# A change to a kernel

A Trainium2 kernel in raw Bass. Each change is traced through the code before it is run; then its result is given, and at the end why.

## The inputs

From the reference program:

~~~python
D_MODEL = 1024
BATCH = 1
SEQ = 256
DEPTH = 1
EPS = 1e-6
CHUNK = 64
GLA_HEADS = 4
GLA_DK = 128
GLA_DV = 256
GLA_QK = GLA_HEADS * GLA_DK
GLA_V = GLA_HEADS * GLA_DV
GLA_GATE_RANK = 16
GLA_GATE_TEMP = 16.0
RET_HEADS = 4
RET_DK = 256
RET_DV = 512
RET_QK = RET_HEADS * RET_DK
RET_V = RET_HEADS * RET_DV
ROPE_BASE = 10000.0
IN_SPLITS = (GLA_QK, GLA_QK, GLA_V, GLA_V, GLA_GATE_RANK, RET_QK, RET_QK, RET_V, RET_V, D_MODEL, D_MODEL)
D_IN = sum(IN_SPLITS)
N_GROUPS = 4
EXPERTS_PER_GROUP = 8
N_EXPERTS = N_GROUPS * EXPERTS_PER_GROUP
TOP_K_IN_GROUP = 2
EXPERT_HIDDEN = 512
EXPERT_BLOCK = 128
DEPTH_2 = 2
N_MIXERS = 2
N_HGRN_LAYERS = (DEPTH_2 + 1) // 2
N_MLA_LAYERS = DEPTH_2 // 2
RMS_EPS = 1e-6
HGRN_EXPAND = 128
HGRN_HEADS = D_MODEL // HGRN_EXPAND
HGRN_VDIM = D_MODEL // HGRN_HEADS
HGRN_CHUNK = 64
MLA_HEADS = D_MODEL // 128
MLA_NOPE = 128
MLA_ROPE = 64
MLA_QK_HEAD = MLA_NOPE + MLA_ROPE
MLA_V_HEAD = 128
MLA_Q_LORA = D_MODEL // 4
ROPE_THETA = 10000.0
def setup_inputs(seed=0):
    out = dict(first_inputs(seed))
    for name, value in second_inputs(seed + 1).items():
        if name != "x":
            out[name + "_2"] = value
    return out
def setup_inputs(seed=0):
    import zlib
    import numpy as np
    out = dict(_drawn_inputs(seed))
    spreads = {}
    factors = {'gla_norm_w': 2.866,
     'router_group_b': 2.753,
     'router_expert_b': 3.168,
     'norm_mix_2': 3.07,
     'norm_ffn_2': 2.961,
     'hgrn_out_norm_2': 4.305,
     'mla_q_a_norm_2': 8.0,
     'mla_kv_a_norm_2': 8.0,
     'mla_q_norm_2': 8.0,
     'mla_k_norm_2': 8.0,
     'ffn_conv_b_2': 5.889}
    for name, (base, spread) in spreads.items():
        noise = np.random.default_rng([zlib.crc32(name.encode()), seed]).standard_normal(out[name].shape)
        drawn = base * np.exp(spread * noise) if base else spread * noise
        out[name] = __import__('jax').numpy.asarray(drawn.astype(out[name].dtype))
    for name, factor in factors.items():
        out[name] = (out[name] * factor).astype(out[name].dtype)
    return out
~~~

## The kernel

This version passes the check below. Parts that the changes do not touch are left out, as marked.

~~~python
from contextlib import ExitStack
import numpy as np
import concourse.bass as bass
from concourse import mybir
F32 = mybir.dt.float32
F32R = mybir.dt.float32r
I32 = mybir.dt.int32
U32 = mybir.dt.uint32
U8 = mybir.dt.uint8
ALU = mybir.AluOpType
ACT = mybir.ActivationFunctionType
AX = mybir.AxisListType
P = 128
T = 256
D = 1024
EPS = 1e-6
# ... lines 17 to 24 left out
FT = 22
# ... lines 26 to 45 left out
    def inc(self, *key, by=1):
        self.n += by
        self.value[key] = self.n
        return self.sem, by
    def mark(self, *key):
        self.value[key] = self.n
    def got(self, *key):
        return self.sem, self.value.get(key)
class Engine:
    def __init__(self, engine):
        self.engine, self.passed = engine, {}
    def wait_ge(self, sem, value):
        if self.passed.get(sem.name, 0) < value:
            self.passed[sem.name] = value
            self.engine.wait_ge(sem, value)
# ... lines 61 to 76 left out
        self.tensor_reduce, self.reciprocal, self.memset = engine.tensor_reduce, engine.reciprocal, engine.memset
# ... lines 78 to 95 left out
    def wait_ge(self, sem, value):
        pass
    def then_inc(self, sem, value):
        return self
# ... lines 100 to 104 left out
        self.ap, self.taken = ap, []
# ... lines 106 to 120 left out
        before, fallback, after = build(quiet, quiet, quiet, quiet, quiet)
# ... lines 122 to 127 left out
        before, fallback, after = build(*engines)
# ... lines 129 to 137 left out
def layout(nc, io, out, new, banks_ps):
# ... lines 139 to 154 left out
    H = fixed.new([P, 2, D], F32, "H")
    xh_at = fixed.place
    XH, XL = fixed.new([P, 8, T], F32R, "XH"), fixed.new([P, 8, T], F32R, "XL")
# ... lines 158 to 164 left out
    st, epst, warmed, lbt = fixed.new([P, 64], F32, "st"), fixed.new([P, 1], F32, "eps"), fixed.new([P, 1], F32, "warmed"), fixed.new([P, 4, 8], F32, "lbt")
# ... lines 166 to 173 left out
    def PR(name, i, n=1):
        return prm[:, PCOL[name] + i:PCOL[name] + i + n]
    ident = C("ident")
# ... lines 177 to 254 left out
    def hi_of(u):
        x, y = units[u][1].shape[1], units[u][1].shape[2]
        return hi[slot_of(u)][:, 0:x * y].rearrange("p (x y) -> p x y", y=y)
    def lo_of(u):
        x, y = units[u][1].shape[1], units[u][1].shape[2]
        return lo[slot_of(u)][:, 0:x * y].rearrange("p (x y) -> p x y", y=y)
# ... lines 261 to 368 left out
    xs5 = at(oh_at, [P, 2, D], F32, "xs5")
    cc, cn = at(oh_at + 8192, [P, 2, 512], F32, "cc"), at(oh_at + 12288, [P, 2, 512], F32, "cn")
    kr, krot = m.new([P, 2, 64]), m.new([P, 2, 64])
    CH, CL = m.new([P, 4, T], F32R), m.new([P, 4, T], F32R)
    qn = at(m.place, [P, 8, T], F32, "qn")
    Kt, Qt, Vt = m.new([P, 2, 8, 192]), m.new([P, 2, 8, 192]), m.new([P, 2, 8, P])
# ... lines 375 to 378 left out
    junk, cs2 = [m.new([P, 256]) for _ in range(4)], m.new([P, 16])
    ms, ss, rr = m.new([P, 48]), m.new([P, 2, 2, 8]), m.new([P, 2, 2, 8])
    RAW = [new(f"raw{i}_landed") for i in range(2)]
    WH, WL, WU = new("w_hi_made"), new("w_lo_made"), new("w_unit_used")
# ... lines 383 to 385 left out
    NORM = Trio(new, "norm")
    MIX, GLA, RET, ANG, LB = (Trio(new, n) for n in ("mix", "gla", "ret", "angles", "lower_bound"))
    ROUTE, MOE, FALL = Trio(new, "route"), Trio(new, "experts"), Trio(new, "fallback")
# ... lines 389 to 391 left out
    FF, ML = [Trio(new, f"ffn{l}") for l in range(2)], Trio(new, "mla")
    LAST = Trio(new, "last_norm")
    def build(pe, dve, act, sp, pool):
        bank = [Bank(b) for b in banks_ps]
        b_ = [b.ap for b in bank]
# ... lines 397 to 407 left out
        def act_split(upto):
            while at_hi[0] < min(upto, len(units)):
                u = at_hi[0]
                at_hi[0] += 1
                t, v = units[u]
                act.wait_ge(*RAW[t % 2].got(t))
                if u >= N1 + 6 or 4 <= u < N1:
                    act.wait_ge(*WU.got(u - (4 if u < N1 else 6)))
                elif u >= N1 + 4:
                    act.wait_ge(*MOE.pe.got("dn", NE - 1, 1))
                elif u >= N1:
                    act.wait_ge(*MOE.pe.got(*w_used(slot_end[W_HI[(u - N1) // 2]])))
                act.activation(hi_of(u), v, ACT.Copy).then_inc(*WH.inc(u))
        def dve_split(upto):
            while at_lo[0] < min(upto, len(units)):
                u = at_lo[0]
                at_lo[0] += 1
                t, v = units[u]
                dve.wait_ge(*RAW[t % 2].got(t))
                dve.wait_ge(*WH.got(u))
                if N1 <= u < N1 + 4:
                    dve.wait_ge(*MOE.pe.got(*w_used(slot_end[W_LO[(u - N1) // 2]])))
                dve.tensor_tensor(lo_of(u), v, hi_of(u), ALU.subtract).then_inc(*WL.inc(u))
        def act_tile(u, n, ahead, sides=(), half=False):
# ... lines 432 to 436 left out
        def dve_tile(u, n, ahead, sides=(), half=False):
# ... lines 438 to 442 left out
        def act_wide(u, ahead, sides=()):
            act_split(u + 2 + ahead)
            step(*sides)
            step(*sides)
        def dve_wide(u, ahead, sides=()):
            dve_split(u + 2 + ahead)
            step(*sides)
            step(*sides)
        def re_unit(t, i):
            return 2 * (t - i % 2) + 1 + i % 2
        def three(dst, wh, wl, xh, xl, weights_move, start, stop):
            if weights_move:
                first, second, third = (xh, wh), (xl, wh), (xh, wl)
            else:
                first, second, third = (wh, xh), (wh, xl), (wl, xh)
            pe.matmul(dst, first[0], first[1], start=start, stop=False)
            pe.matmul(dst, second[0], second[1], start=False, stop=False)
            return pe.matmul(dst, third[0], third[1], start=False, stop=stop)
        def pe_tile(u, n, b, kt, xh, xl, ready, taken, sides=(), half=False):
# ... lines 462 to 477 left out
        def pe_wide(u, b, kt, n, xh, xl, ready, taken, sides=()):
            for s, key in bank[b].taken:
                pe.wait_ge(*s.got(*key))
            hk = kt // 2
            for t in range(2):
                for k in range(kt):
                    uu = u + k // hk
                    pe.wait_ge(*WH.got(uu))
                    pe.wait_ge(*WL.got(uu))
                    for s, key in ready(k):
                        pe.wait_ge(*s.got(*key))
                    done = three(b_[b][:, t * n:(t + 1) * n], hi_of(uu)[:, k % hk, :], lo_of(uu)[:, k % hk, :],
                                 xh[:, k, t * P:(t + 1) * P], xl[:, k, t * P:(t + 1) * P], True, k == 0, k == kt - 1)
                    if t == 1 and k == hk - 1:
                        done.then_inc(*WU.inc(u))
                if t == 1:
                    done.then_inc(*WU.inc(u + 1))
                step(*sides)
            bank[b].taken = taken
# ... lines 497 to 503 left out
        def act_norm(i, xs, wname, w0, after, between=None):
            S = NORM
            for s, key in after:
                act.wait_ge(*s.got(*key))
            act.activation(xs[:, 0, :], H[:, 0, :], ACT.Square, accum_out=st[:, 16:17]).then_inc(*S.act.inc(i, "sq"))
            act.wait_ge(*S.act.got(i, "sq"))
            act.wait_ge(*S.dve.got(i, "sq"))
            act.wait_ge(*EPSV.got("eps"))
            act.activation(st[:, 32:34], st[:, 16:18], ACT.Sqrt, bias=epst[:, 0:1], scale=1.0 / D).then_inc(*S.act.inc(i, "root"))
            act.wait_ge(*S.dve.got(i, "rstd"))
            act_norm_out(i, xs, H, wname, w0, between)
# ... lines 515 to 527 left out
        def dve_norm(i, xs, wname, w0, after, between=None):
            S = NORM
            for s, key in after:
                dve.wait_ge(*s.got(*key))
            dve.scalar_tensor_tensor(xs[:, 1, :], H[:, 1, :], 1.0, H[:, 1, :], ALU.mult, ALU.mult,
                                     accum_out=st[:, 17:18]).then_inc(*S.dve.inc(i, "sq"))
            dve.wait_ge(*S.act.got(i, "root"))
            dve.reciprocal(st[:, 0:2], st[:, 32:34]).then_inc(*S.dve.inc(i, "rstd"))
            dve.wait_ge(*S.dve.got(i, "rstd"))
            dve_norm_out(i, xs, H, wname, w0, between)
# ... lines 538 to 551 left out
        def pe_norm(i, xs):
            pe.wait_ge(*LD["cst"].got())
            for kk in range(0, 8, 2):
                b = bank[kk // 2]
                for s, key in b.taken:
                    pe.wait_ge(*s.got(*key))
                pe.wait_ge(*NORM.dve.got(i, "x", kk // 2))
                pe.wait_ge(*NORM.act.got(i, "x", kk // 2))
                for j in range(2):
                    for t in range(2):
                        k = kk + j
                        done = pe.transpose(b.ap[:, j * T + t * P:j * T + t * P + P], xs[:, t, k * P:(k + 1) * P], ident)
                done.then_inc(*NORM.pe.inc(i, "t", kk))
                b.taken = [(NORM.act, (i, "h", kk + 1)), (NORM.dve, (i, "l", kk + 1))]
# ... lines 566 to 595 left out
        def act_piece(i, p, wname, w0):
            act.wait_ge(*NORM.pe.got(i, "t", 2 * p))
            for j in range(2):
                k = 2 * p + j
                act.activation(XH[:, k, :], b_[4 + p][:, j * T:(j + 1) * T], ACT.Copy,
                               scale=PR(wname, w0 + k)).then_inc(*NORM.act.inc(i, "h", k))
# ... lines 602 to 626 left out
        def normed(i):
            return lambda k: [(NORM.act, (i, "h", k)), (NORM.dve, (i, "l", k))]
# ... lines 629 to 785 left out
        def act_rstd(X, n, src, sq, width, row, b, after, hold=()):
# ... lines 787 to 841 left out
        def act_gla():
# ... lines 843 to 845 left out
            for hp in range(2):
                act.wait_ge(*X.pe.got("gate", hp))
                for j in range(2):
                    h = 2 * hp + j
                    act.activation(gE[:, h * T:(h + 1) * T], b_[4 + hp][:, j * T:(j + 1) * T], ACT.Abs,
                                   bias=PR("gk_bias", h)).then_inc(*X.act.inc("abs", h))
# ... lines 852 to 1143 left out
        def act_mixer():
# ... lines 1145 to 1150 left out
            def keep(t, dst, func, name, i, scale=1.0):
                act.wait_ge(*WU.got(2 * t))
                act.activation(dst[:, 2 * i:2 * i + 2, :], b_[t % 4][:, :].rearrange("p (j n) -> p j n", j=2), func,
                               scale=scale).then_inc(*MIX.act.inc(name, i))
# ... lines 1155 to 1172 left out
            for i in range(8):
                act_wide(2 * t - 1, 2, sides)
                act.wait_ge(*WU.got(2 * t))
                for t_ in range(2):
                    act.activation(rv[:, t_, 256 * i:256 * i + 256], b_[t % 4][:, t_ * 256:t_ * 256 + 256], ACT.Copy,
                                   accum_out=vm[:, t_, i:i + 1]).then_inc(*MIX.act.inc("rv", i, t_))
# ... lines 1179 to 1210 left out
        def dve_mixer():
# ... lines 1212 to 1273 left out
            for i in range(4):
# ... lines 1275 to 1277 left out
                for c in range(256 // n):
                    hs = H[:, :, 256 * i + n * c:256 * i + n * c + n]
# ... lines 1280 to 1332 left out
        def act_squares(i, blocks):
            act.wait_ge(*MIX.dve.got("H", i))
            for t in blocks:
                act.activation(squared[:, 2 * i + t, :], H[:, t, 256 * i:256 * i + 256], ACT.Square,
                               accum_out=st[:, 40 + 4 * t + i:41 + 4 * t + i]).then_inc(*ROUTE.act.inc("sq", i, t))
# ... lines 1338 to 1340 left out
        def act_route():
            R = ROUTE.act
# ... lines 1343 to 1349 left out
            for q in range(2):
                for t in range(2):
                    part = slice(512 * q, 512 * q + 512)
                    act.activation(uP[:, t, part].rearrange("t (four p) -> t four p", four=4),
                                   H[:, t, part].rearrange("t (p four) -> t four p", four=4), ACT.Copy,
                                   scale=st[:, t:t + 1]).then_inc(*R.inc("uP", q, t))
# ... lines 1356 to 1369 left out
        def dve_route():
            R = ROUTE.dve
            dve.wait_ge(*R.got("g8"))
            dve.wait_ge(*MIX.dve.got("H", 3))
            dve.scalar_tensor_tensor(squared7[:, :], H[:, 1, 768:1024], 1.0, H[:, 1, 768:1024], ALU.mult, ALU.mult,
                                     accum_out=st[:, 47:48]).then_inc(*R.inc("sq"))
            dve.wait_ge(*R.got("sq"))
            dve.wait_ge(*ROUTE.act.got("sq", 3, 0))
            dve.tensor_reduce(st[:, 48:50], st[:, 40:48].rearrange("p (t i) -> p t i", t=2), AX.X, ALU.add).then_inc(*R.inc("sum"))
# ... lines 1379 to 1458 left out
        def act_gather(r, half):
# ... lines 1460 to 1462 left out
            for j in range(4):
                d = 4 * half + j
                act.activation(xg[r % 2][:, d, :], b_[x_bank[r, half]][:, 64 * j:64 * j + 64], ACT.Copy,
                               scale=PR("norm_ffn_x", d)).then_inc(*MOE.act.inc("x", r, d))
# ... lines 1467 to 1590 left out
        def dve_experts():
# ... lines 1592 to 1615 left out
            def combine(p_, last=None):
                for t_ in range(2):
                    for j in range(2):
                        n = 2 * t_ + j
                        hs = H[:, t_, 512 * j:512 * j + 512]
# ... lines 1621 to 1623 left out
                        dve.tensor_tensor(hs, hs, b_[c_bank(p_, n)][:, :], ALU.add).then_inc(*M.dve.inc("H", p_, n))
# ... lines 1625 to 1651 left out
        def sp_fallback():
            F = FALL
# ... lines 1654 to 1668 left out
        def pe_fallback():
            F = FALL
# ... lines 1671 to 1702 left out
        def act_fallback():
            F = FALL
# ... lines 1705 to 1719 left out
        def dve_fallback():
            F = FALL
# ... lines 1722 to 1725 left out
            for e in range(NE):
# ... lines 1727 to 1731 left out
                for n in range(4):
                    hs = H[:, n // 2, n % 2 * 512:n % 2 * 512 + 512]
# ... lines 1734 to 1739 left out
        def act_last_norm():
            S = LAST
            act_split(N1 + 1)
            def squares(x, src, t, j, col):
                act.activation(xs3[:, t, 512 * j:512 * j + 512], src[:, t, 512 * j:512 * j + 512], ACT.Square,
                               accum_out=st[:, col:col + 1]).then_inc(*S.act.inc(x, t, j))
# ... lines 1746 to 1759 left out
            dve.tensor_scalar(st[:, 26:28], st[:, 24:26], EPS / D, EPS * EPS, ALU.mult, ALU.add).then_inc(*S.dve.inc("eps"))
            dve.wait_ge(*S.act.got("g", 1, 1))
            dve.tensor_tensor(st[:, 30:32], st[:, 8:12:2], st[:, 9:12:2], ALU.add).then_inc(*S.dve.inc("sum"))
# ... lines 1763 to 1766 left out
        def act_first_out():
# ... lines 1768 to 1772 left out
            for t in range(2):
                act.wait_ge(*NORM.dve.got(3, "x", 3))
                act.activation(H[:, t, :], gained[:, t, :], ACT.Copy, scale=st[:, 4 + t:5 + t]).then_inc(*S.act.inc("H", t))
        def dve_first_out():
            S = LAST
            dve.wait_ge(*S.act.got("rootH"))
            dve.reciprocal(st[:, 4:6], st[:, 36:38]).then_inc(*S.dve.inc("rH"))
        def unit2(t):
            return N1 + 2 * t
        AHEAD = 4
# ... lines 1783 to 1788 left out
        def pool_after():
            pool.wait_ge(*NORM.dve.got(3, "l", 7))
# ... lines 1791 to 1793 left out
        def sp_after():
# ... lines 1795 to 1804 left out
            sp.wait_ge(*FF[1].dve.got("H", 1, 1))
            sp.dma_start(out.rearrange("b (t p) d -> p (b t) d", p=P), H[:, :, :]).then_inc(*LD["out"].inc(by=16))
            sp.wait_ge(*LD["out"].got())
        def pe_hgrn_heads(a):
            X, h0, part = HS[a], 4 * a, slice(4 * a * T, (4 * a + 4) * T)
# ... lines 1810 to 1825 left out
        def act_hgrn_heads(a):
            X, h0, part = HS[a], 4 * a, slice(4 * a * T, (4 * a + 4) * T)
# ... lines 1828 to 1830 left out
            for h in range(h0, h0 + 4):
                act.activation(E_[:, h * T:(h + 1) * T], k_[:, h, :], ACT.Ln, scale=lbt[:, 3, h:h + 1],
                               bias=lbt[:, 2, h:h + 1]).then_inc(*X.act.inc("ln", h - h0))
# ... lines 1834 to 1839 left out
            act.activation(g_[:, h0:h0 + 4, :], g_[:, h0:h0 + 4, :], ACT.Silu).then_inc(*X.act.inc("silu"))
            yield
            for h in range(4):
                act.wait_ge(*X.dve.got("scaled", h))
                act.activation(OH2[:, h0 + h, :], o_[:, h0 + h, :], ACT.Copy).then_inc(*X.act.inc("OH", h))
            yield
        def dve_hgrn_heads(a):
            X, h0, part = HS[a], 4 * a, slice(4 * a * T, (4 * a + 4) * T)
# ... lines 1848 to 1850 left out
            for h in range(h0, h0 + 4):
                dve.tensor_scalar(k_[:, h, :], k_[:, h, :], lbt[:, 1, h:h + 1], lbt[:, 3, h:h + 1], ALU.mult,
                                  ALU.add).then_inc(*X.dve.inc("k", h - h0))
# ... lines 1854 to 1870 left out
            for h in range(5):
# ... lines 1872 to 1876 left out
                if h:
                    g = h - 1
                    dve.wait_ge(*X.act.got("OH", g))
                    dve.tensor_tensor(OL2[:, h0 + g, :], o_[:, h0 + g, :], OH2[:, h0 + g, :], ALU.subtract).then_inc(*X.dve.inc("OL", g))
# ... lines 1881 to 1892 left out
        def dve_result(n, unit, made, w0):
            for i in range(4):
# ... lines 1895 to 1897 left out
                dve.wait_ge(*WU.got(unit(i) + 1))
                hs = H[:, :, 256 * i:256 * i + 256]
                dve.tensor_tensor(hs, hs, b_[i].rearrange("p (t n) -> p t n", t=2), ALU.add).then_inc(*made.inc("H", i))
# ... lines 1901 to 1921 left out
        def act_hgrn():
# ... lines 1923 to 1928 left out
            def keep(t, dst, func, name, j):
                act.wait_ge(*WU.got(unit2(t) + 1))
# ... lines 1931 to 1935 left out
            for i in range(4):
                act_wide(unit2(8 + i), AHEAD, sides)
                act.wait_ge(*WU.got(unit2(8 + i) + 1))
                act.activation(v_[:, :, 256 * i:256 * i + 256], b_[i].rearrange("p (t n) -> p t n", t=2),
                               ACT.Copy).then_inc(*HG.act.inc("v", i))
# ... lines 1941 to 1987 left out
        def ffn_tile(l, name, j):
            t = 20 if l == 0 else 20 + 33 + 11
            n = 3 * j - (1 if j else 0) + (0 if name == "g" else 1 if name == "u" else 2)
            if name == "d":
                n = 3 * j + 4 if j < FT // 2 - 1 else 3 * FT // 2 - 1
            return t + n
        def pe_ffn(l, made):
            F, x = FF[l], normed(4 + 2 * l)
            def first():
# ... lines 1997 to 2001 left out
                for part in (range(6), range(6, 8)):
                    for j in range(2):
                        pe.wait_ge(*WH.got(u + j))
                        pe.wait_ge(*WL.got(u + j))
                        for k in part:
                            for s, key in x(k):
                                pe.wait_ge(*s.got(*key))
                            done = three(b_[2 * j][:, 0:T], hi_of(u + j)[:, k, :], lo_of(u + j)[:, k, :], XH[:, k, :], XL[:, k, :],
                                         False, k == 0, k == 7)
                        if k == 7:
                            done.then_inc(*WU.inc(u + j))
# ... lines 2013 to 2016 left out
            def down(j, final):
                r, u = j % 2, unit2(ffn_tile(l, "d", j))
# ... lines 2019 to 2027 left out
                for k, t, c in order:
                    pe.wait_ge(*WH.got(u + k))
                    pe.wait_ge(*WL.got(u + k))
                    done = three(b_[4 + 2 * t + c][:, :], hi_of(u + k)[:, 0, 512 * c:512 * c + 512], lo_of(u + k)[:, 0, 512 * c:512 * c + 512],
                                 DH[r][:, k, t * P:t * P + P], DL[r][:, k, t * P:t * P + P], True, j == 0 and k == 0, final and k == 1)
                    if (t, c) == (1, 1):
# ... lines 2034 to 2039 stand in the diff
                if j:
                    pe_tile(unit2(ffn_tile(l, "g", j)), 2, 2 * j % 4, 8, XH, XL, x, [(F.dve, ("us", "g", j))])
                else:
                    first()
                pe_tile(unit2(ffn_tile(l, "u", j)), 2, (2 * j + 1) % 4, 8, XH, XL, x, [(F.dve, ("us", "u", j))])
                if j:
                    down(j - 1, False)
            down(FT // 2 - 1, True)
        def act_ffn(l, sides):
            F = FF[l]
            def bias_and_last_tap(name, j, dst, m0):
                act.wait_ge(*F.dve.got("us", name, j))
                for h in range(2):
                    act.activation(dst[:, h, :], us[name == "u"][:, h, :], ACT.Identity,
                                   bias=PR("conv_b", 44 * l + m0 + h), scale=PR("conv_w", 132 * l + 88 + m0 + h)).then_inc(*F.act.inc(name, j, h))
            for j in range(FT // 2):
                r = j % 2
                u = unit2(ffn_tile(l, "g", j))
                act_split(u + 8)
# ... lines 2059 to 2062 left out
                act_split(u + 9)
# ... lines 2064 to 2071 left out
                if j >= 2:
                    act.wait_ge(*WU.got(unit2(ffn_tile(l, "d", j - 2)) + 1))
                act.activation(DH[r][:, :, :], hd[r][:, :, :], ACT.Copy).then_inc(*F.act.inc("DH", j))
            act_warm(ACT.Sqrt)
            act_split(unit2(ffn_tile(l, "d", FT // 2 - 1)) + 2 + AHEAD)
        def dve_ffn(l, sides):
            F = FF[l]
            def scaled(name, j):
                dve.wait_ge(*WU.got(unit2(ffn_tile(l, name, j)) + 1))
                dve.wait_ge(*NORM.dve.got(4 + 2 * l, "rsb"))
# ... lines 2082 to 2089 left out
            def other_taps(name, j, dst, m0):
                dve.wait_ge(*F.act.got(name, j, 1))
                for h in range(2):
                    y, x, c = dst[:, h, :], us[name == "u"][:, h, :], 132 * l + m0 + h
                    dve.scalar_tensor_tensor(y[:, 1:T], x[:, 0:T - 1], PR("conv_w", c + 44), y[:, 1:T], ALU.mult,
                                             ALU.add).then_inc(*F.dve.inc(name + "1", j, h))
                    dve.wait_ge(*F.dve.got(name + "1", j, h))
                    dve.scalar_tensor_tensor(y[:, 2:T], x[:, 0:T - 2], PR("conv_w", c), y[:, 2:T], ALU.mult,
                                             ALU.add).then_inc(*F.dve.inc(name, j, h))
            for j in range(FT // 2):
                r = j % 2
                u = unit2(ffn_tile(l, "g", j))
                dve_split(u + 7)
                step(*sides)
                scaled("g", j)
                dve_split(u + 8)
                other_taps("g", j, Y[0][r], 2 * j)
                dve_split(u + 9)
                step(*sides)
                scaled("u", j)
                dve_split(u + 10)
                other_taps("u", j, Y[1][r], FT + 2 * j)
                dve.wait_ge(*F.act.got("silu", j))
                dve.wait_ge(*F.dve.got("u", j, 1))
                dve.tensor_tensor(hd[r][:, :, :], hd[r][:, :, :], Y[1][r][:, :, :], ALU.mult).then_inc(*F.dve.inc("m", j))
# ... lines 2115 to 2150 stand in the diff
                    for t in range(2):
                        b = bank[up_bank(name, i, c, t)]
                        for s, key in b.taken:
                            pe.wait_ge(*s.got(*key))
                        pe.wait_ge(*X.dve.got("CL", j, 1))
                        for k in range(2):
                            pe.wait_ge(*WH.got(u + k))
                            pe.wait_ge(*WL.got(u + k))
                            done = three(b.ap[:, 0:n], hi_of(u + k)[:, 0, c * n:(c + 1) * n], lo_of(u + k)[:, 0, c * n:(c + 1) * n],
                                         CH[:, 2 * j + k, t * P:t * P + P], CL[:, 2 * j + k, t * P:t * P + P], True, k == 0, k == 1)
                            if k == 0 and (c, t) == (1, 1):
                                done.then_inc(*WU.inc(u))
                        done.then_inc(*(WU.inc(u + 1) if (c, t) == (1, 1) else X.pe.inc("up", name, i, c, t)))
                        b.taken = [(X.act, ("v" if name == "k" else "q", i, c, t))]
            def turn_k(h):
# ... lines 2166 to 2169 left out
                for t in range(2):
                    pe.transpose(b.ap[:, t * P:t * P + P], Kt[:, t, h, 0:P], ident)
                for t in range(2):
                    done = pe.transpose(b.ap[0:64, T + t * P:T + t * P + P], Kt[:, t, h, P:192], ident)
                done.then_inc(*X.pe.inc("kT", h))
                b.taken = [(X.act, ("kq", h))]
            def turn_q(h):
# ... lines 2177 to 2179 left out
                pe.wait_ge(*X.dve.got("rope", "q", h // 4, 1))
# ... lines 2181 to 2197 left out
            def turn_p(h):
# ... lines 2199 to 2202 left out
                for j in range(3):
                    done = pe.transpose(b.ap[:, j * P:(j + 1) * P], ps[h % 3][:, j * P:(j + 1) * P], ident)
                done.then_inc(*X.pe.inc("pT", h))
                b.taken = [(X.act, ("pt", h))]
            def attend(h):
                b, p3 = bank[6 + h % 2], pt[h % 2]
                for s, key in b.taken:
                    pe.wait_ge(*s.got(*key))
                pe.wait_ge(*X.act.got("pt", h))
                pe.wait_ge(*X.act.got("v", 1, 1, 1))
# ... lines 2213 to 2222 stand in the diff
                turn_k(h)
            up("q", 1, 0, 384)
            for h in range(4, 8):
# ... lines 2226 to 2237 left out
            for i in range(4):
                pe_wide(unit2(O_TILE + i), i, 8, 256, OH3, OL3, heads, [(X.dve, ("H", i))], turns)
        def sq_latent(j, t):
# ... lines 2241 to 2293 stand in the diff
                               scale=1.0 / 192).then_inc(*X.act.inc("qroot", i))
            def turn_k(h):
                act.wait_ge(*X.pe.got("kT", h))
                b = b_[4 + h % 4]
                act.activation(kn[:, h, :], b[:, 0:T], ACT.Copy, scale=PR("k_nope", 0)).then_inc(*X.act.inc("kn", h))
                act.activation(kq[:, h, :], b[0:64, T:2 * T], ACT.Copy).then_inc(*X.act.inc("kq", h))
            def turn_q(h):
                act.wait_ge(*X.pe.got("qT", h))
                act.activation(qn[:, h, :], b_[h % 2][:, 0:T], ACT.Copy, scale=PR("q_nope", 0)).then_inc(*X.act.inc("qn", h))
            def turn_p(h):
# ... lines 2304 to 2306 left out
                act.activation(pt[h % 2][:, :, :], b_[4 + h % 2][:, 0:384].rearrange("p (j i) -> p j i", j=3),
                               ACT.Copy).then_inc(*X.act.inc("pt", h))
            def score(h):
                mx = 4 * h
                for i, (a, z) in enumerate(((0, P), (P, 384))):
                    act.wait_ge(*X.dve.got("-max", h, i))
                    act.activation(ps[h % 3][:, a:z], ps[h % 3][:, a:z], ACT.Exp, bias=ms[:, mx + i:mx + i + 1],
                                   accum_out=ms[:, mx + 2 + i:mx + 3 + i]).then_inc(*X.act.inc("exp", h, i))
# ... lines 2315 to 2336 stand in the diff
                if h < 8:
                    turn_q(h)
                if 3 <= h < 11:
# ... lines 2340 to 2375 stand in the diff
                a = [y[:, :, 0:nh, :] for y in ra]
                for j in range(4):
                    dve.tensor_tensor(a[j], (x1, x2, x2, x1)[j], b(j), ALU.mult).then_inc(*X.dve.inc("part", name, i, j))
                dve.wait_ge(*X.dve.got("part", name, i, 3))
# ... lines 2380 to 2386 stand in the diff
                        for h in range(2):
                            hh = 4 * i + 2 * c + h
                            sum_sq(sq_heads("k", i, c, t) + h, Kt[:, t, hh, 0:P], ss[:, 1, t, hh:hh + 1])
            def k_scale(i):
                hs = slice(4 * i, 4 * i + 4)
                sr = cs2[:, 4:6].rearrange("p (t o) -> p t o", o=1).to_broadcast([P, 2, 4])
                dve.wait_ge(*X.dve.got("sq", sq_heads("k", i, 1, 1) + 1))
                dve.tensor_tensor(ss[:, 1, :, hs], ss[:, 1, :, hs], sr, ALU.add).then_inc(*X.dve.inc("ksum", i))
                dve.wait_ge(*X.act.got("kroot", i))
                dve.reciprocal(ss[:, 1, :, hs], rr[:, 1, :, hs]).then_inc(*X.dve.inc("krstd", i))
                dve.wait_ge(*X.dve.got("krstd", i))
                r4 = ss[:, 1, :, hs].rearrange("p t (h o) -> p t h o", o=1)
                dve.tensor_tensor(Kt[:, :, hs, 0:P], Kt[:, :, hs, 0:P], r4.to_broadcast([P, 2, 4, P]), ALU.mult).then_inc(*X.dve.inc("knope", i))
                kb = krot[:, :, :].rearrange("p t (o n) -> p t o n", o=1).to_broadcast([P, 2, 4, 64])
# ... lines 2401 to 2407 stand in the diff
                        for h in range(2):
                            hh = 4 * i + 2 * c + h
                            sum_sq(sq_heads("q", i, c, t) + h, Qt[:, t, hh, :], ss[:, 0, t, hh:hh + 1])
            def q_scale(i):
                hs = slice(4 * i, 4 * i + 4)
                x = Qt[:, :, hs, P:192]
                dve.wait_ge(*X.dve.got("sq", sq_heads("q", i, 1, 1) + 1))
                rope(x, 0, x, 4, "q", i)
                dve.wait_ge(*X.act.got("qroot", i))
                dve.reciprocal(ss[:, 0, :, hs], rr[:, 0, :, hs]).then_inc(*X.dve.inc("qrstd", i))
                dve.wait_ge(*X.dve.got("qrstd", i))
                dve.tensor_scalar(ss[:, 0, :, hs], ss[:, 0, :, hs], float(192.0 ** -0.5), None, ALU.mult).then_inc(*X.dve.inc("qscale", i))
# ... lines 2420 to 2422 left out
            def score(h):
# ... lines 2424 to 2435 left out
                dve.reciprocal(ms[:, mx:mx + 2], ms[:, mx + 2:mx + 4]).then_inc(*X.dve.inc("1/sum", h))
                dve.wait_ge(*X.dve.got("1/sum", h))
                for i, (a, z) in enumerate(parts):
                    dve.tensor_scalar(s[:, a:z], s[:, a:z], ms[:, mx + i:mx + i + 1], None, ALU.mult).then_inc(*X.dve.inc("p", h, i))
# ... lines 2440 to 2470 stand in the diff
            sp_before()
            pool_before()
# ... lines 2473 to 2489 left out
        def after():
# ... lines 2491 to 2495 left out
            pe_mla()
            pe_ffn(1, ML.dve)
# ... lines 2498 to 2510 stand in the diff
       "expert_w_down", "hgrn_w_in_2", "hgrn_w_out_2", "mla_w_in_2", "mla_w_q_up_2", "mla_w_kv_up_2", "mla_w_out_2",
       "ffn_w_up_2", "ffn_w_down_2"]
def constants():
    p = np.arange(P)
    c = {}
    c["ident"] = np.eye(P)
# ... lines 2517 to 2574 left out
~~~

## The check

Each version is built for the chip and then run in the instruction-level simulator with its race detector on. The run must end, and the outputs must be finite and agree with the reference within bounds. A version can fail by a data race, a semaphore race, a deadlock, NaN or inf, wrong values, a read of memory that it has not written, or a refusal by the build. The simulator fills memory that was never written with NaN and refuses most reads of bytes that still belong to an earlier tile.

## Change 1, to the kernel above

~~~diff
--- before.py
+++ after.py
@@ -2034,6 +2034,8 @@
                         done.then_inc(*WU.inc(u + k))
                     elif final and k == 1:
                         done.then_inc(*F.pe.inc("sum", t, c))
+                        if l == 0 and (t, c) == (1, 0):
+                            pe_block(0, 0)
                 for n in range(4):
                     bank[4 + n].taken = [(F.dve, ("H", n // 2, n % 2))]
             for j in range(FT // 2):
@@ -2115,36 +2117,67 @@
                 dve.wait_ge(*F.act.got("DH", j))
                 dve.tensor_tensor(DL[r][:, :, :], hd[r][:, :, :], DH[r][:, :, :], ALU.subtract).then_inc(*F.dve.inc("DL", j))
             dve_split(unit2(ffn_tile(l, "d", FT // 2 - 1)) + 2 + AHEAD)
-            for t in range(2):
-                for c in range(2):
-                    hs = H[:, t, 512 * c:512 * c + 512]
-                    dve.wait_ge(*(WU.got(unit2(ffn_tile(l, "d", FT // 2 - 1)) + 1) if (t, c) == (1, 1) else F.pe.got("sum", t, c)))
-                    dve.tensor_tensor(hs, hs, b_[4 + 2 * t + c][:, :], ALU.add).then_inc(*F.dve.inc("H", t, c))
+        def dve_ffn_result(l, t, c):
+            hs = H[:, t, 512 * c:512 * c + 512]
+            dve.wait_ge(*(WU.got(unit2(ffn_tile(l, "d", FT // 2 - 1)) + 1) if (t, c) == (1, 1) else FF[l].pe.got("sum", t, c)))
+            dve.tensor_tensor(hs, hs, b_[4 + 2 * t + c][:, :], ALU.add).then_inc(*FF[l].dve.inc("H", t, c))
+        BLOCK_BANK = {(0, 0): 3, (0, 1): 4, (1, 0): 5, (1, 1): 6}
+        def pe_block(t, c):
+            b = bank[BLOCK_BANK[t, c]]
+            for s, key in b.taken:
+                pe.wait_ge(*s.got(*key))
+            pe.wait_ge(*FF[0].dve.got("H", t, c))
+            for j in range(4):
+                k = 4 * c + j
+                done = pe.transpose(b.ap[:, j * P:(j + 1) * P], H[:, t, k * P:(k + 1) * P], ident)
+            done.then_inc(*NORM.pe.inc(5, "t", t, c))
+            b.taken = [(NORM.act, (5, "h", t, 4 * c + 3)), (NORM.dve, (5, "l", t, 4 * c + 3))]
+        def act_block(t, c):
+            act.wait_ge(*NORM.pe.got(5, "t", t, c))
+            for j in range(4):
+                k = 4 * c + j
+                act.activation(XH[:, k, t * P:(t + 1) * P], b_[BLOCK_BANK[t, c]][:, j * P:(j + 1) * P], ACT.Copy,
+                               scale=PR("norm_mix_2", 8 + k)).then_inc(*NORM.act.inc(5, "h", t, k))
+        def dve_block(t, c):
+            for j in range(4):
+                k = 4 * c + j
+                dve.wait_ge(*NORM.act.got(5, "h", t, 4 * c + 3))
+                dve.scalar_tensor_tensor(XL[:, k, t * P:(t + 1) * P], b_[BLOCK_BANK[t, c]][:, j * P:(j + 1) * P], PR("norm_mix_2", 8 + k),
+                                         XH[:, k, t * P:(t + 1) * P], ALU.mult, ALU.subtract).then_inc(*NORM.dve.inc(5, "l", t, k))
         MT = 53
         C_TILE, K_TILE, Q_TILE, O_TILE = {1: MT, 2: MT + 1, 0: MT + 2}, (MT + 3, MT + 4), (MT + 5, MT + 6), MT + 7
         C_WIDTH, C_BANK = (256, 256, 64), {1: 0, 2: 1, 0: 2}
         c_dst = (cc[:, :, 0:256], cc[:, :, 256:512], kr[:, :, :])
-        T_BANK = {1: 3, 0: 0}
+        T_BANK = {1: 3, 0: 7}
         UP_BANK = {("k", 0): 0, ("k", 1): 1, ("q", 0): 1, ("q", 1): 1}
         def up_bank(name, i, c, t):
             return (UP_BANK[name, i] + 2 * c + t) % 4
         def pe_mla():
-            X, x = ML, normed(5)
-            pe_norm(5, xs5)
+            X = ML
+            def latent(j, t):
+                u, n, b = unit2(C_TILE[j]), C_WIDTH[j], bank[C_BANK[j]]
+                for s, key in b.taken if t == 0 else []:
+                    pe.wait_ge(*s.got(*key))
+                for k in range(8):
+                    pe.wait_ge(*WH.got(u + k // 4))
+                    pe.wait_ge(*WL.got(u + k // 4))
+                    pe.wait_ge(*NORM.act.got(5, "h", t, k))
+                    pe.wait_ge(*NORM.dve.got(5, "l", t, k))
+                    done = three(b.ap[:, t * n:(t + 1) * n], hi_of(u + k // 4)[:, k % 4, :], lo_of(u + k // 4)[:, k % 4, :],
+                                 XH[:, k, t * P:(t + 1) * P], XL[:, k, t * P:(t + 1) * P], True, k == 0, k == 7)
+                    if t == 1 and k % 4 == 3:
+                        done.then_inc(*WU.inc(u + k // 4))
+                b.taken = [(X.act, ("c", j))]
             def turn_latent(j):
                 b = bank[T_BANK[j]]
                 for s, key in b.taken:
                     pe.wait_ge(*s.got(*key))
-                pe.wait_ge(*X.dve.got("cn", j))
-                pe.wait_ge(*X.act.got("cn", j))
+                pe.wait_ge(*X.act.got("c", j))
                 for k in range(2):
                     for t in range(2):
-                        done = pe.transpose(b.ap[:, k * T + t * P:k * T + t * P + P], cn[:, t, 256 * j + k * P:256 * j + (k + 1) * P], ident)
+                        done = pe.transpose(b.ap[:, k * T + t * P:k * T + t * P + P], cc[:, t, 256 * j + k * P:256 * j + (k + 1) * P], ident)
                 done.then_inc(*X.pe.inc("cT", j))
                 b.taken = [(X.dve, ("CL", j, 1))]
-            def turn_kv():
-                turn_latent(1)
-                yield
             def up(name, i, j, n):
                 u = unit2((K_TILE if name == "k" else Q_TILE)[i])
                 for c in range(2):
@@ -2213,10 +2246,18 @@
                 pe.matmul(b.ap[:, 0:T], Vt[:, 0, h, :], p3[:, 0:2, :].rearrange("p a i -> p (a i)"), start=True, stop=False)
                 pe.matmul(b.ap[:, P:T], Vt[:, 1, h, :], p3[:, 2, :], start=False, stop=True).then_inc(*X.pe.inc("attend", h))
                 b.taken = [(X.act, ("OH", h)), (X.dve, ("OL", h))]
-            for j in (1, 2, 0):
-                pe_wide(unit2(C_TILE[j]), C_BANK[j], 8, C_WIDTH[j], XH, XL, x, [(X.act, ("c", j))], [turn_kv()] if j == 0 else [])
+            pe_block(0, 1)
+            latent(1, 0)
+            pe_block(1, 0)
+            pe_block(1, 1)
+            latent(2, 0)
+            latent(1, 1)
+            latent(0, 0)
+            latent(0, 1)
+            turn_latent(1)
+            latent(2, 1)
+            turn_latent(0)
             up("k", 0, 1, 512)
-            turn_latent(0)
             up("k", 1, 1, 512)
             up("q", 0, 0, 384)
             for h in range(4):
@@ -2241,53 +2282,45 @@
             return {1: 0, 2: 2, 0: 4}[j] + t
         def sq_heads(name, i, c, t):
             return 6 + 16 * (name == "q") + 8 * i + 4 * c + 2 * t
-        def act_mla(after):
+        def act_mla():
             X = ML
-            act_norm(5, xs5, "norm_mix_2", 8, after)
-            def latent(j, sides=()):
+            def latent(j):
                 u, n = unit2(C_TILE[j]), C_WIDTH[j]
-                act_wide(u, AHEAD, sides)
                 act.wait_ge(*WU.got(u + 1))
                 act.activation(c_dst[j], b_[C_BANK[j]][:, 0:2 * n].rearrange("p (t n) -> p t n", t=2), ACT.Copy).then_inc(*X.act.inc("c", j))
-            def latent_norm(j):
-                act.wait_ge(*X.dve.got("sq", sq_latent(j, 1)))
-                act.activation(cs2[:, 8 + 2 * j:10 + 2 * j], cs2[:, 2 * j:2 * j + 2], ACT.Sqrt, bias=epst[:, 0:1],
-                               scale=1.0 / 256).then_inc(*X.act.inc("croot", j))
-                act.wait_ge(*X.dve.got("crstd", j))
-                act.activation(cn[:, 1, 256 * j:256 * j + 256], cc[:, 1, 256 * j:256 * j + 256], ACT.Copy,
-                               scale=cs2[:, 13 + 2 * j:14 + 2 * j]).then_inc(*X.act.inc("cn", j))
+            def rope_latent():
+                act.wait_ge(*X.dve.got("r"))
+                act.wait_ge(*WU.got(unit2(C_TILE[2]) + 1))
+                for t in range(2):
+                    act.activation(kr[:, t, :], b_[C_BANK[2]][:, 64 * t:64 * t + 64], ACT.Copy, scale=st[:, 52 + t:53 + t]).then_inc(*X.act.inc("c", 2))
             def turn_latent(j):
                 act.wait_ge(*X.pe.got("cT", j))
                 for k in range(2):
                     act.activation(CH[:, 2 * j + k, :], b_[T_BANK[j]][:, k * T:(k + 1) * T], ACT.Copy,
                                    scale=PR(("q_a", "kv_a")[j], k)).then_inc(*X.act.inc("CH", j, k))
-            def turn_kv():
-                turn_latent(1)
-                yield
             def up_done(name, i, c, t):
                 if (c, t) == (1, 1):
                     return WU.got(unit2((K_TILE if name == "k" else Q_TILE)[i]) + 1)
                 return X.pe.got("up", name, i, c, t)
             def k_up(i):
-                act_split(unit2(K_TILE[i]) + 2 + AHEAD)
                 for c in range(2):
                     for t in range(2):
                         b4, h0 = b_[up_bank("k", i, c, t)][:, :].rearrange("p (h d) -> p h d", h=2), 4 * i + 2 * c
                         act.wait_ge(*up_done("k", i, c, t))
-                        act.activation(Kt[:, t, h0:h0 + 2, 0:P], b4[:, :, 0:P], ACT.Copy).then_inc(*X.act.inc("k", i, c, t))
-                        act.activation(Vt[:, t, h0:h0 + 2, :], b4[:, :, P:2 * P], ACT.Copy).then_inc(*X.act.inc("v", i, c, t))
+                        act.wait_ge(*X.dve.got("crstd"))
+                        act.activation(Kt[:, t, h0:h0 + 2, 0:P], b4[:, :, 0:P], ACT.Copy, scale=cs2[:, 14 + t:15 + t]).then_inc(*X.act.inc("k", i, c, t))
+                        act.activation(Vt[:, t, h0:h0 + 2, :], b4[:, :, P:2 * P], ACT.Copy, scale=cs2[:, 14 + t:15 + t]).then_inc(*X.act.inc("v", i, c, t))
             def k_scale(i):
                 act.wait_ge(*X.dve.got("ksum", i))
                 act.activation(rr[:, 1, :, 4 * i:4 * i + 4], ss[:, 1, :, 4 * i:4 * i + 4], ACT.Sqrt, bias=epst[:, 0:1],
                                scale=1.0 / 192).then_inc(*X.act.inc("kroot", i))
             def q_up(i):
-                act_split(unit2(Q_TILE[i]) + 2 + AHEAD)
                 for c in range(2):
                     for t in range(2):
                         act.wait_ge(*up_done("q", i, c, t))
                         h0 = 4 * i + 2 * c
                         act.activation(Qt[:, t, h0:h0 + 2, :], b_[up_bank("q", i, c, t)][:, 0:384].rearrange("p (h d) -> p h d", h=2),
-                                       ACT.Copy).then_inc(*X.act.inc("q", i, c, t))
+                                       ACT.Copy, scale=cs2[:, 12 + t:13 + t]).then_inc(*X.act.inc("q", i, c, t))
             def q_scale(i):
                 act.wait_ge(*X.dve.got("sq", sq_heads("q", i, 1, 1) + 1))
                 act.activation(rr[:, 0, :, 4 * i:4 * i + 4], ss[:, 0, :, 4 * i:4 * i + 4], ACT.Sqrt, bias=epst[:, 0:1],
@@ -2315,22 +2348,35 @@
             def attend(h):
                 act.wait_ge(*X.pe.got("attend", h))
                 act.activation(OH3[:, h, :], b_[6 + h % 2][:, 0:T], ACT.Copy).then_inc(*X.act.inc("OH", h))
+            act_block(0, 0)
+            act_block(0, 1)
+            act_split(unit2(C_TILE[0]) + 2)
+            act_block(1, 0)
+            act_block(1, 1)
+            for t in range(2):
+                act.activation(xs5[:, t, :], H[:, t, :], ACT.Square, accum_out=st[:, 40 + t:41 + t]).then_inc(*X.act.inc("sqH", t))
+            act.wait_ge(*X.act.got("sqH", 1))
+            act.activation(st[:, 50:52], st[:, 40:42], ACT.Sqrt, bias=epst[:, 0:1], scale=1.0 / D).then_inc(*X.act.inc("root"))
             latent(1)
-            latent(2)
-            latent_norm(1)
-            latent(0, [turn_kv()])
-            latent_norm(0)
+            act_split(unit2(K_TILE[0]) + 2)
+            latent(0)
+            turn_latent(1)
+            act.wait_ge(*X.dve.got("cmean", 0))
+            act.activation(cs2[:, 8:12], cs2[:, 8:12], ACT.Sqrt).then_inc(*X.act.inc("croot"))
+            rope_latent()
+            turn_latent(0)
+            act_split(unit2(K_TILE[1]) + 2)
             k_up(0)
-            turn_latent(0)
+            act_split(unit2(Q_TILE[0]) + 2)
             k_scale(0)
             k_up(1)
+            act_split(unit2(Q_TILE[1]) + 2)
             k_scale(1)
             q_up(0)
-            q_scale(0)
             for h in range(4):
                 turn_k(h)
             q_up(1)
-            q_scale(1)
+            q_scale(0)
             for h in range(4, 8):
                 turn_k(h)
             for h in range(12):
@@ -2340,36 +2386,34 @@
                     turn_p(h - 3)
                 if 1 <= h < 9:
                     score(h - 1)
+                if h == 2:
+                    q_scale(1)
                 if h >= 4:
                     attend(h - 4)
+                    if h < 8:
+                        act_split(unit2(O_TILE) + h - 3)
             act_result(6, lambda i: unit2(O_TILE + i), ML.dve, 8)
-        def dve_mla(after):
+        def dve_mla():
             X = ML
-            dve_norm(5, xs5, "norm_mix_2", 8, after)
             def sum_sq(n, src, acc):
                 if n >= 4:
                     dve.wait_ge(*X.dve.got("sq", n - 4))
                 dve.scalar_tensor_tensor(junk[n % 4][:, 0:src.shape[-1]], src, 1.0, src, ALU.mult, ALU.mult,
                                          accum_out=acc).then_inc(*X.dve.inc("sq", n))
-            def latent(j, sides=()):
-                dve_wide(unit2(C_TILE[j]), AHEAD, sides)
+            def latent(j):
                 dve.wait_ge(*X.act.got("c", j))
                 for t in range(2):
                     sum_sq(sq_latent(j, t), c_dst[j][:, t, :], cs2[:, 2 * j + t:2 * j + t + 1])
-            def latent_norm(j):
-                dve.wait_ge(*X.act.got("croot", j))
-                dve.reciprocal(cs2[:, 12 + 2 * j:14 + 2 * j], cs2[:, 8 + 2 * j:10 + 2 * j]).then_inc(*X.dve.inc("crstd", j))
-                dve.wait_ge(*X.dve.got("crstd", j))
-                dve.tensor_scalar(cn[:, 0, 256 * j:256 * j + 256], cc[:, 0, 256 * j:256 * j + 256], cs2[:, 12 + 2 * j:13 + 2 * j], None,
-                                  ALU.mult).then_inc(*X.dve.inc("cn", j))
+            def latent_mean(j):
+                dve.wait_ge(*X.dve.got("sq", sq_latent(j, 1)))
+                dve.wait_ge(*X.dve.got("eps"))
+                dve.scalar_tensor_tensor(cs2[:, 8 + 2 * j:10 + 2 * j], cs2[:, 2 * j:2 * j + 2], 1.0 / 256, st[:, 54:56], ALU.mult,
+                                         ALU.add).then_inc(*X.dve.inc("cmean", j))
             def turn_latent(j):
                 dve.wait_ge(*X.act.got("CH", j, 1))
                 for k in range(2):
                     dve.scalar_tensor_tensor(CL[:, 2 * j + k, :], b_[T_BANK[j]][:, k * T:(k + 1) * T], PR(("q_a", "kv_a")[j], k),
                                              CH[:, 2 * j + k, :], ALU.mult, ALU.subtract).then_inc(*X.dve.inc("CL", j, k))
-            def turn_kv():
-                turn_latent(1)
-                yield
             def rope(x, n, dst, nh, name, i):
                 b = lambda j: trigs[:, n, j, :, :].rearrange("p t (o n) -> p t o n", o=1).to_broadcast([P, 2, nh, 32])
                 x1, x2 = x[:, :, :, 0:32], x[:, :, :, 32:64]
@@ -2380,7 +2424,6 @@
                 dve.tensor_tensor(dst[:, :, :, 0:32], a[0], a[1], ALU.subtract).then_inc(*X.dve.inc("rope", name, i, 0))
                 dve.tensor_tensor(dst[:, :, :, 32:64], a[2], a[3], ALU.add).then_inc(*X.dve.inc("rope", name, i, 1))
             def k_up(i):
-                dve_split(unit2(K_TILE[i]) + 2 + AHEAD)
                 for c in range(2):
                     for t in range(2):
                         dve.wait_ge(*X.act.got("k", i, c, t))
@@ -2401,7 +2444,6 @@
                 dve.wait_ge(*X.dve.got("rope", "k", 0, 1))
                 dve.tensor_tensor(Kt[:, :, hs, P:192], kb, r4.to_broadcast([P, 2, 4, 64]), ALU.mult).then_inc(*X.dve.inc("k", i))
             def q_up(i):
-                dve_split(unit2(Q_TILE[i]) + 2 + AHEAD)
                 for c in range(2):
                     for t in range(2):
                         dve.wait_ge(*X.act.got("q", i, c, t))
@@ -2440,31 +2482,54 @@
             def attend(h):
                 dve.wait_ge(*X.act.got("OH", h))
                 dve.tensor_tensor(OL3[:, h, :], b_[6 + h % 2][:, 0:T], OH3[:, h, :], ALU.subtract).then_inc(*X.dve.inc("OL", h))
+            for t, c in ((0, 0), (0, 1), (1, 0)):
+                dve_ffn_result(0, t, c)
+            dve_block(0, 0)
+            dve_block(0, 1)
+            dve_ffn_result(0, 1, 1)
+            dve_split(unit2(C_TILE[0]) + 2)
+            dve_block(1, 0)
+            dve_block(1, 1)
+            dve.wait_ge(*X.act.got("sqH", 1))
+            dve.tensor_scalar(st[:, 54:56], st[:, 40:42], EPS / D, EPS * EPS, ALU.mult, ALU.add).then_inc(*X.dve.inc("eps"))
+            dve.wait_ge(*X.act.got("root"))
+            dve.reciprocal(st[:, 52:54], st[:, 50:52]).then_inc(*X.dve.inc("r"))
             latent(1)
+            latent_mean(1)
+            dve_split(unit2(K_TILE[0]) + 2)
+            latent(0)
+            latent_mean(0)
+            turn_latent(1)
+            dve.wait_ge(*X.act.got("croot"))
+            dve.reciprocal(cs2[:, 12:16], cs2[:, 8:12]).then_inc(*X.dve.inc("crstd"))
             latent(2)
-            latent_norm(1)
+            turn_latent(0)
             dve.wait_ge(*ANG2.dve.got("trig", 1, 3))
             rope(kr[:, :, :].rearrange("p t (o n) -> p t o n", o=1), 1, krot[:, :, :].rearrange("p t (o n) -> p t o n", o=1), 1, "k", 0)
-            latent(0, [turn_kv()])
-            latent_norm(0)
+            dve_split(unit2(K_TILE[1]) + 2)
             k_up(0)
-            turn_latent(0)
+            dve_split(unit2(Q_TILE[0]) + 2)
             k_scale(0)
             k_up(1)
+            dve_split(unit2(Q_TILE[1]) + 2)
             k_scale(1)
             q_up(0)
             dve.wait_ge(*X.dve.got("rope", "k", 0, 1))
             q_scale(0)
-            q_up(1)
-            dve.wait_ge(*X.dve.got("rope", "q", 0, 1))
-            q_scale(1)
             for h in range(12):
                 if h < 8:
                     turn_q(h)
                 if 1 <= h < 9:
                     score(h - 1)
+                if h == 1:
+                    q_up(1)
+                    dve.wait_ge(*X.dve.got("rope", "q", 0, 1))
+                if h == 2:
+                    q_scale(1)
                 if h >= 4:
                     attend(h - 4)
+                    if h < 8:
+                        dve_split(unit2(O_TILE) + h - 3)
             dve_result(6, lambda i: unit2(O_TILE + i), ML.dve, 8)
         rest_ = {}
         def before():
@@ -2498,13 +2563,16 @@
             next(rest_["act"])
             act_hgrn()
             act_ffn(0, [act_angles2()])
-            act_mla([(FF[0].dve, ("H", 1, 1))])
+            act_mla()
             act_ffn(1, [])
             next(rest_["dve"])
             dve_hgrn()
             dve_ffn(0, [dve_angles2()])
-            dve_mla([(FF[0].dve, ("H", 1, 1))])
+            dve_mla()
             dve_ffn(1, [])
+            for t in range(2):
+                for c in range(2):
+                    dve_ffn_result(1, t, c)
         return before, fallback, after
     return build
 INS = ["x", "positions", "w_in", "gla_gk_up", "w_branch_gla", "w_branch_ret", "w_out", "expert_w_gate", "expert_w_up",
~~~

### Trace

1. The hunks in order.
   - `down` calls `pe_block(0, 0)` after the final (1,0) sum (bank 3).
   - The four H adds move from `dve_ffn` to `dve_ffn_result`. `pe_block`, `act_block` and `dve_block` write XH/XL per token block through banks 3, 4, 5, 6. `T_BANK[0]` goes from 0 to 7.
   - PE latents are split per t (banks 0, 1, 2). `turn_latent` transposes raw `cc`. The PE order changes.
   - ACT drops `act_norm` and the `cn` scaling, scales by `cs2[:, 12:16]` and `st[:, 52:54]`, and moves splits and `q_scale`.
   - DVE gets the eps, mean and reciprocal steps, and moves `q_up(1)` and `q_scale(1)` into the head loop.
   - `after` adds the results for l = 1.

2. `pe_block(0,0)` sits between the (1,0) and (1,1) sums. Can it hang? It waits for `FF[0].dve` H(0,0). DVE reaches `dve_ffn_result(0,0,0)` after `dve_split(U+4)`, with U = `unit2(53)`. That result waits for `sum`(0,0). The `order` lines are left out; the `elif` increments `sum` for each non-(1,1) block at k = 1. With natural order, (0,0) and (0,1) come before (1,0), so DVE proceeds without the (1,1) matmul. The split of U+3 needs WU(U-3), the second unit of d9 (tile 51), used before `down(10)`. No cycle is visible.

3. Bank 3 there: tile u of j = 9 used (2·9+1)%4 = 3, taken `("us","u",9)`; j = 10 uses banks 0 and 1. The wait covers it. The open group is in bank 7, and a transpose into bank 3 clears only bank 3's bits.

4. Does writing XH early race with the FFN's reads? The last reader is the u tile of j = 10, earlier on PE. `act_block` waits for `NORM.pe` (5,"t",0,0), and PE matmuls complete in program order, as the Trainium skill's TensorE page states. DVE waits for ACT's last h of the block, so XL and its PSUM read follow too, with ACT's reads of the bank finished.

5. The other blocks. Bank 4 is taken by H(0,0), bank 5 by H(0,1), bank 6 by H(1,0), set by `bank[4 + n].taken`. (0,1) waits H(0,1). (1,1) waits H(1,1), which DVE does after `dve_block(0,1)`, needing only `pe_block(0,1)` and WU(U-1). PE runs `pe_block(0,1)`, latent(1,0), then (1,0) and (1,1). DVE's split to U+6 falls after H(1,1) and needs ACT's split, which waits WU(U-2) and WU(U-1), both given in `down`. It drains.

6. `latent(j,t)` halves share a bank: latent(1,0) finishes, later latent(1,1) sets start in bank 0. Start clears bits, not data, and the first half's group has ended, so columns 0:256 survive. ACT reads only after WU(U+1), issued at t = 1, k = 7. Taken waits at t = 0 are `us` g10 (bank 0), u10 (bank 1) and g9 (bank 2).

7. WU order is now U, U+1, U+4, U+5, U+2, U+3. Values are keyed at PE issue, so `got` follows the new order. The split to K0+2 = U+8 needs WU(U) and WU(U+1): ready after latent(1,1). The split to U+10 needs WU(U+2) and WU(U+3): ACT does it after `rope_latent`, which waits for WU(U+3). The split to U+12 needs U+4 and U+5; to U+14 needs U+6 and U+7, the first `up`. O units U+14..U+17 need U+8..U+11, all used before the heads.

8. Middle order. PE: latent(0,1), turn_latent(1), latent(2,1), turn_latent(0). ACT: c1, c0, CH1, croot (waits cmean 0), c2, CH0. DVE: c1, mean, c0, mean, CL1, crstd (waits croot), sq of c2, CL0. Each wait points to an earlier item; turn_latent(0) needs c0 and bank 7 taken H(1,1). Bank 3 holds the block's h and l keys before turn_latent(1). No cycle.

9. New numbers. Raw latent c' is the true one without r. c'·r/sqrt(r²·mean+eps) = c'/sqrt(mean+eps/r²), and eps/r² = EPS·sum/D + EPS². The `tensor_scalar` with `EPS / D, EPS * EPS` gives that in st 54:56. Means land in cs2 8:10 (j = 0) and 10:12 (j = 1), reciprocals in 12:16. K and V use 14+t, Q uses 12+t. `kr` takes st 52+t, which is r. All are token-per-partition columns, legal as scale pointers.

10. Who writes these first? st 40:42 by the Squares, awaited by `sqH`; 50:52 by root; 52:54 after root; 54:56 after `sqH`. `latent_mean` waits for `eps` and sq 1 or sq 5. The croot wait on cmean(0) covers cmean(1), an earlier count. `k_up` waits for crstd; `q_up` is later on ACT. The `xs5` scratch write follows H(1,1) through `pe_block(1,1)`. Other users of st 50:56 are in omitted lines.

11. `sum_sq` indices now run 0, 1, 4, 5, 2, 3. n = 4 waits for sq 0 and uses junk 0; 5 waits for sq 1; 2 and 3 use junk 2 and 3; 6 waits for sq 2. No unwaited reuse of junk. `k_scale` reads cs2 4:6 after a later sq of the K heads, so it is covered.

12. `("c",2)` is incremented twice; `got` returns the last, so bank 1 and `kr` are complete. `up("k",0)` on banks 0..3 waits for c1, c2, c0 and CL(1,1).

13. Heads. ACT `q_scale(0)` now follows `q_up(1)`; DVE blocks in `q_scale(0)` for qroot 0. ACT meanwhile needs kT 0..3, whose K scaling DVE finished, and up q1, whose banks are released by ACT's q0 copies and whose units were split before. It reaches `q_scale(0)`.

14. h = 1: DVE does score(0), then `q_up(1)`. h = 2: ACT score(1) waits for DVE's score(1), which precedes DVE `q_scale(1)`; ACT gives qroot 1 after sq of q1, from h = 1. PE needs `rope` q 1 only from head 4. Rope scratch `ra` against the score buffers `ps`: both placements are left out, so an overlay cannot be tested. `qn` lies over Kt's first 8192 of 12288 bytes; all turn_k transposes precede turn_q, and late Q work touches only Qt and ss.

15. OH3/OL3 placement against cc: cc's last PE reads come before any attend, with ordering through CH. For l = 1, four results follow `dve_ffn(1)` in the same t, c order, so SP's wait on H(1,1) still ends last.

16. No fault stands in the printed lines. The riskiest access is XH/XL being overwritten from inside `down`, closed by `act.wait_ge(*NORM.pe.got(5, "t", t, c))`. What stays open is unseen placement of `ra` and spare `st` columns. The forecast is that the version should pass.

Verdict before the run: it passes the check (chance of passing: 78 in 100).

### Result

The version passed the check.

## Why change 1 passed

A near version failed with a data race:

~~~text
PsumBankConflict: PSUM bank conflict (core 0): DVE READ(bank3) and the earlier Activation READ(bank3) both use PSUM bank 3, partitions 0-31, and nothing orders them: the earlier instruction is Activation instruction #823 and engine DVE is only synchronized with Activation instructions through #821.
Prior Instruction I-18419 : ACT Activation out=[dt.float32r@XH_2_50_set+768:[[2048, 128], [1, 128]]] in=[dt.float32@bank3_set+384:[[512, 128], [1, 128]], 0, dt.float32@prm_14_62_set+35:[[897, 128], [1, 1]], 0] func=ActivationFunctionType.Copy  update:S[norm_act]++1
[cut]
~~~

From that version to this one:

~~~diff
--- before.py
+++ after.py
@@ -2142,5 +2142,5 @@
             for j in range(4):
                 k = 4 * c + j
-                dve.wait_ge(*NORM.act.got(5, "h", t, k | 1))
+                dve.wait_ge(*NORM.act.got(5, "h", t, 4 * c + 3))
                 dve.scalar_tensor_tensor(XL[:, k, t * P:(t + 1) * P], b_[BLOCK_BANK[t, c]][:, j * P:(j + 1) * P], PR("norm_mix_2", 8 + k),
                                          XH[:, k, t * P:(t + 1) * P], ALU.mult, ALU.subtract).then_inc(*NORM.dve.inc(5, "l", t, k))
@@ -2486,6 +2486,6 @@
                 dve_ffn_result(0, t, c)
             dve_block(0, 0)
+            dve_block(0, 1)
             dve_ffn_result(0, 1, 1)
-            dve_block(0, 1)
             dve_split(unit2(C_TILE[0]) + 2)
             dve_block(1, 0)
~~~

`act_block` and `dve_block` read the same PSUM bank, four column blocks each. The place most likely to break is a DVE read of `b_[BLOCK_BANK[t, c]]` while a later ACT read of that bank is in flight, although the two touch different columns. The line that prevents this is `dve.wait_ge(*NORM.act.got(5, "h", t, 4 * c + 3))`: DVE starts only after ACT's fourth read.

The near version waited for `k | 1`, so for block (0, 0) the first two DVE reads waited only for h 1. The message's ACT instruction #823 reads `bank3_set+384` (3·128, so j = 3) and writes `XH_2_50_set+768` (3·256, so k = 3, t = 0). DVE was synchronized only through #821, which is two instructions earlier, likely k = 1. The message does not print the DVE instruction; it is likely the j = 0 or j = 1 read.

The deciding rule is in the message (both "use PSUM bank 3, partitions 0-31, and nothing orders them") and in the Trainium skill's PSUM page, which counts two engines in one bank and quadrant as a collision, reads against reads included. In the other direction, the next PE use of the bank waits for both keys in `b.taken`. The chip was not run.

The trace in hindsight. The forecast was right. Step 4 decided it: "DVE waits for ACT's last h of the block ... with ACT's reads of the bank finished". Step 16 named the XH/XL overwrite as the riskiest access instead of this bank sharing. Two steps contain false words. Step 5, "needing only `pe_block(0,1)` and WU(U-1)": `dve_block(0,1)` also waits for `NORM.act` h (0, 7). Step 14, "late Q work touches only Qt and ss": it also writes `junk`, `rr` and the rope scratch `ra`. Neither changes the outcome. Steps 2, 10, 14 and 15 leaned on left-out lines (`order`, other users of `st`, placement of `ra`, `ps` and OH3). The pass shows that the simulator found no conflict there; it does not show the placements.

To carry over. When two engines read one PSUM bank and quadrant in several column pieces, check that the second engine's first read waits for the first engine's last read there, or that every pair of their reads is otherwise ordered, since disjoint columns and read-only access do not make it safe.
